# A change to a kernel

A Trainium2 kernel in Tile. Each change is traced through the code before it is run; then its result is given, and at the end why.

## The inputs

From the reference program:

~~~python
D_MODEL = 1024
BATCH = 1
SEQ = 256
DEPTH = 2
GRID_W = 64
CTX_LEN = 256
HEAD_DIM = 64
RET_HEADS = 4
RET_DK = 64
RET_DV = 128
RET_CHUNK = 128
WIN_Q_HEADS = 4
WIN_KV_HEADS = 2
WINDOW = 128
GLB_Q_HEADS = 4
GLB_KV_HEADS = 2
BLOCK_Q = 128
ROPE_BASE = 10000.0
N_EXPERTS = 16
N_GROUPS = 4
EXPERTS_PER_GROUP = N_EXPERTS // N_GROUPS
TOP_K = 2
D_EXPERT = 1024
MOE_BLOCK = 256
EPS = 1e-6
ADA_INIT = 0.3
NEG_INF = -1e30
SPLIT_SIZES = (RET_HEADS * RET_DK, RET_HEADS * RET_DK, RET_HEADS * RET_DV, RET_HEADS * RET_DV,
               WIN_Q_HEADS * HEAD_DIM, WIN_KV_HEADS * HEAD_DIM, WIN_KV_HEADS * HEAD_DIM,
               GLB_Q_HEADS * HEAD_DIM, GLB_KV_HEADS * HEAD_DIM, GLB_KV_HEADS * HEAD_DIM)
D_IN = sum(SPLIT_SIZES)
D_MIX = RET_HEADS * RET_DV + WIN_Q_HEADS * HEAD_DIM + GLB_Q_HEADS * HEAD_DIM
kernel_name = 'hybrid_parallel_heads_retention_swa_axial_moe_dit'
_drawn_inputs = setup_inputs
def setup_inputs(seed: int = 0) -> dict:
    key = jax.random.key(seed)
    ks = jax.random.split(key, 20)
    f32 = jnp.float32
    nrm = lambda k, shape, scale: jax.random.normal(k, shape, f32) * scale
    base_gamma = 1.0 - jnp.power(2.0, -5.0 - jnp.arange(RET_HEADS, dtype=f32))
    base_logit = jnp.log(base_gamma) - jnp.log1p(-base_gamma)
    return {
        'x': nrm(ks[0], (BATCH, SEQ, D_MODEL), 1.0),
        'c': nrm(ks[1], (BATCH, D_MODEL), 1.0),
        'ctx': nrm(ks[2], (BATCH, CTX_LEN, D_MODEL), 1.0),
        'c_ctx': nrm(ks[3], (D_MODEL,), 1.0),
        'ada_w': nrm(ks[4], (DEPTH, D_MODEL, 6 * D_MODEL), ADA_INIT * D_MODEL ** -0.5),
        'ada_b': nrm(ks[5], (DEPTH, 6 * D_MODEL), 0.02),
        'norm1': 1.0 + nrm(ks[6], (DEPTH, D_MODEL), 0.02),
        'norm2': 1.0 + nrm(ks[7], (DEPTH, D_MODEL), 0.02),
        'w_in': nrm(ks[8], (DEPTH, D_MODEL, D_IN), D_MODEL ** -0.5),
        'w_out': nrm(ks[9], (DEPTH, D_MIX, D_MODEL), D_MIX ** -0.5),
        'ret_decay': base_logit[None, None, :] + nrm(ks[10], (DEPTH, 2, RET_HEADS), 0.1),
        'win_qk_gain': 1.0 + nrm(ks[11], (DEPTH, 2, HEAD_DIM), 0.02),
        'win_sink': nrm(ks[12], (DEPTH, WIN_Q_HEADS), 0.5),
        'glb_qk_gain': 1.0 + nrm(ks[13], (DEPTH, 2, HEAD_DIM), 0.02),
        'w_router': nrm(ks[14], (D_MODEL, N_EXPERTS), D_MODEL ** -0.5),
        'b_router': nrm(ks[15], (N_EXPERTS,), 0.01),
        'w_gate_up': nrm(ks[16], (DEPTH, N_EXPERTS, D_MODEL, 2 * D_EXPERT), D_MODEL ** -0.5),
        'w_down': nrm(ks[17], (DEPTH, N_EXPERTS, D_EXPERT, D_MODEL), D_EXPERT ** -0.5),
    }
def setup_inputs(seed=0):
    import zlib
    import numpy as np
    out = dict(_drawn_inputs(seed))
    spreads = {}
    factors = {'norm1': 8.0, 'win_qk_gain': 8.0, 'win_sink': 8.0, 'glb_qk_gain': 8.0}
    for name, (base, spread) in spreads.items():
        noise = np.random.default_rng([zlib.crc32(name.encode()), seed]).standard_normal(out[name].shape)
        drawn = base * np.exp(spread * noise) if base else spread * noise
        out[name] = __import__('jax').numpy.asarray(drawn.astype(out[name].dtype))
    for name, factor in factors.items():
        out[name] = (out[name] * factor).astype(out[name].dtype)
    return out
~~~

## The kernel

This version passes the check below. Parts that the changes do not touch are left out, as marked.

~~~python
from collections import deque
from contextlib import ExitStack
import numpy as np
import concourse.bass as bass
import concourse.tile as tile
from concourse import mybir
F32 = mybir.dt.float32
F32R = mybir.dt.float32r
BF = mybir.dt.bfloat16
I32 = mybir.dt.int32
AF = mybir.ActivationFunctionType
OP = mybir.AluOpType
# ... lines 13 to 16 left out
DEPTH = 2
NE = 16
EPS = 1e-6
# ... lines 20 to 26 stand in the diff
        self.ring = deque(range(RING))
        self.open = deque(range(RING, n))
    def tile(self, i, name):
        return i, self.pool.tile([128, 2048], F32, tag=f"pg{i}", name=name)
    def get(self, name):
        return self.tile(self.open.popleft(), name)
    def put(self, i):
        (self.ring if i < RING else self.open).append(i)
class Kernel:
    def __init__(self, nc, tc, es, I, out):
        self.nc, self.tc, self.I, self.out = nc, tc, I, out
        pool = lambda name, bufs=1, **k: es.enter_context(tc.tile_pool(name=name, bufs=bufs, **k))
        self.cp = pool("const")
        self.pgs = Pages(pool("pages"), NPAGES)
        self.hip = pool("hi")
        self.sm = pool("small", 2)
# ... lines 43 to 48 stand in the diff
        return self.ps.tile([128, 512], F32, tag=kind, name=name, bufs=dict(A=4, B=3, C=1)[kind])
    def tiny(self, name, shape, dt=F32, bufs=2):
        return self.sm.tile(shape, dt, tag=name, name=name, bufs=bufs)
    def copy(self, out, in_, scale=None, eng=None):
# ... lines 53 to 65 left out
    def rsqrt(self, ss, n, shape, tag):
# ... lines 67 to 71 left out
        v.tensor_scalar(t.bitcast(I32), x.bitcast(I32), 1, None, op0=OP.logical_shift_right)
        v.tensor_scalar(r.bitcast(I32), t.bitcast(I32), -1.0, float(0x5F3759DF), op0=OP.mult, op1=OP.add)
        for _ in range(3):
            v.tensor_tensor(t, r, r, op=OP.mult)
            v.scalar_tensor_tensor(t, t, -0.5, x, op0=OP.mult, op1=OP.mult)
            v.scalar_tensor_tensor(r, t, 1.5, r, op0=OP.add, op1=OP.mult)
        return r
# ... lines 79 to 90 stand in the diff
            return s.rearrange("(k p) n -> p k n", p=128), 4
        if kind == "gu":
            e, k = c[2:]
            return I["w_gate_up"][l, e, k * 128:(k + 1) * 128, :], None
# ... lines 95 to 112 left out
    def take(self, *want):
        self.pump()
        c, i, t = self.flight.popleft()
        assert c == want, (c, want)
        return i, t
    def drop(self, i):
        self.pgs.put(i)
        self.extra -= i >= RING
        self.pump()
# ... lines 122 to 137 left out
    def consts(self):
        nc, I, cp = self.nc, self.I, self.cp
        jp = self.sm.tile([128, 128], I32, tag="sig", name="jp", bufs=2)
        nc.gpsimd.iota(jp, pattern=[[1, 128]], base=0, channel_multiplier=-1)
        self.ident = cp.tile([128, 128], F32, name="ident")
        nc.vector.tensor_scalar(self.ident, jp, 0.0, None, op0=OP.is_equal)
# ... lines 144 to 150 left out
        rows = self.sm.tile([64, 128], F32, tag="sig", name="rows", bufs=2)
# ... lines 152 to 155 left out
        pc = self.bank("B", "pc")
# ... lines 157 to 159 left out
        self.n1col = cols[:, 16:32]
# ... lines 161 to 165 left out
        nc.vector.tensor_scalar(self.pick, jp[:, 0:2], 0.0, None, op0=OP.is_equal)
        sg = cp.tile([128, 16], F32, name="sg")
        nc.scalar.activation(sg, cols[:, 0:16], AF.Exp, scale=-1.0)
        nc.vector.tensor_scalar(sg, sg, 1.0, None, op0=OP.add)
# ... lines 170 to 175 stand in the diff
        I = self.I
        self.xpg = [self.pgs.get("xs") for _ in range(n // 2)]
# ... lines 178 to 183 left out
    def late_consts(self):
        nc, I, cp = self.nc, self.I, self.cp
# ... lines 186 to 206 left out
        self.lg = cp.tile([128, 16], F32, name="lg")
        self.nlg = cp.tile([128, 16], F32, name="nlg")
        self.lg256 = cp.tile([128, 16], F32, name="lg256")
        v.scalar_tensor_tensor(self.lg, p, -2.0, t, op0=OP.mult, op1=OP.add)
        v.tensor_scalar(self.nlg, self.lg, -1.0, None, op0=OP.mult)
        v.tensor_scalar(self.lg256, self.lg, 256.0, None, op0=OP.mult)
# ... lines 213 to 222 stand in the diff
        v.tensor_scalar(self.nsink, self.sink, -1.0, None, op0=OP.mult)
        self.brt = cp.tile([128, 16], F32, name="brt")
        q.dma_start(self.brt, I["b_router"].partition_broadcast(128))
# ... lines 226 to 231 stand in the diff
        bi = self.tiny("bi", [128, 4, 4])
        g.iota(bi, pattern=[[1, 4], [-1, 4]], base=0, channel_multiplier=0, allow_small_or_imprecise_dtypes=True)
        v.tensor_scalar(self.before, bi, 0.0, None, op0=OP.is_gt)
        self.iota1 = cp.tile([128, 128], F32, name="iota1")
# ... lines 236 to 264 stand in the diff
        if k == 0:
            self.AB[l] = self.cp.tile([128, 8, 2], F32, name=f"A{l}"), self.cp.tile([128, 8, 2], F32, name=f"B{l}")
        A, B = self.AB[l]
        p = self.bank("C", "adac")
# ... lines 269 to 275 stand in the diff
        nc.vector.tensor_scalar(B[:, k], p[:, 256:258], self.shcol[:, l, 0, k:k + 1], None, op0=OP.add)
        nc.vector.tensor_scalar(A[:, k], p[:, 258:260], self.shcol[:, l, 1, k:k + 1], self.n1col[:, l * 8 + k:l * 8 + k + 1],
                                op0=OP.add, op1=OP.mult)
    def columns(self, m):
        p = self.bank("B", "modT")
        for q in range(4):
            self.nc.tensor.transpose(p[:, q * 128:(q + 1) * 128], m[:, q * 128:(q + 1) * 128], self.ident)
        return p.rearrange("p (q j r) -> p q j r", q=4, j=4)
# ... lines 284 to 291 stand in the diff
            for j in range(2):
                nc.gpsimd.dma_start(n2[j * 32:j * 32 + 2], self.I["norm2"][l, j * 512:(j + 1) * 512].partition_broadcast(2))
# ... lines 294 to 323 stand in the diff
        with self.tc.issue_after(after.ins):
            nc.vector.memset(zero, 0.0)
            for y in self.Y:
                for r in range(0, y.shape[0], 256):
                    nc.gpsimd.dma_start(y[r:r + 256, :].rearrange("(p i) n -> p i n", i=2), zero.rearrange("p (i n) -> p i n", i=2))
# ... lines 329 to 345 left out
        for i, _ in self.xpg[l:]:
# ... lines 347 to 365 left out
    def modulate(self, l, k, p):
        nc = self.nc
        A, B = self.AB[l]
        h = self.sm.tile([128, 512], F32, tag="sig", name="hm", bufs=2)
# ... lines 370 to 387 left out
    def proj(self, l, n, post):
        last = l == DEPTH - 1
        cols = {0: 256, 3: 256, 4: 256, 1: 0, 2: 512}
        acc = [None] * 4
        start = l == 0 and n == 3
        for h in range(2):
# ... lines 394 to 396 left out
            for s, w in enumerate(self.halves(i, t)):
                if start and s:
                    self.first(2 * h + 1)
                for tt in range(4):
                    c0 = cols[n] if (last and tt >= 2) else 0
                    if c0 == 512:
                        continue
                    if h == 0 and s == 0:
                        acc[tt] = self.bank("A", "px")
                    for k in range(2):
                        kk = h * 4 + s * 2 + k
                        a = tuple(v[:, tt * 128:(tt + 1) * 128] for v in self.hT[kk])
                        b = tuple(v[:, k * 512 + c0:(k + 1) * 512] for v in w)
# ... lines 410 to 428 stand in the diff
        nc = self.nc
        last = l == DEPTH - 1
        qi, raw = self.pgs.get("qkv")
# ... lines 432 to 447 left out
        z = raw[:, :, 0:384].rearrange("p t (h d) -> p t h d", d=64)
        for tt in range(4):
# ... lines 450 to 456 stand in the diff
                for w, (a, b) in enumerate(((0, 4), (4, 6))):
                    for s in range(2):
# ... lines 459 to 477 left out
    def softmax(self, l, m, kv, g, tt, PT):
        nc = self.nc
        QT, hd = self.qtp[m], l * 4 + kv * 2 + g
        rows = slice(kv * 64, kv * 64 + 64)
        c0 = 0 if tt < 2 else 256
# ... lines 483 to 503 left out
        for st in range(c0 // 128, 4):
# ... lines 505 to 507 left out
    def attention(self, l, m):
        nc = self.nc
        last = l == DEPTH - 1
# ... lines 511 to 515 left out
        def values(kv):
            po = self.bank("B", "pv")
            for s, n in ((0, 4), (1, 0 if last else 2)):
                for st in range(n):
                    for g in range(2):
                        nc.tensor.matmul(po[g * 64:g * 64 + 64, s * 256:s * 256 + 256], V(4 - n + st, kv),
                                         PT[kv * 2 + g][s][:, st], start=st == 0, stop=st == n - 1)
# ... lines 523 to 530 stand in the diff
        pipeline([chain(i, *u) for i, u in enumerate(units)], 3)
    def put_yT(self, l, k, p):
        nc = self.nc
        n = 256 if l == DEPTH - 1 else 512
# ... lines 535 to 537 left out
        nc.scalar.activation(hi.bitcast(F32R), p[:, 0:n], AF.Copy)
        nc.vector.tensor_tensor(lo.bitcast(F32R), p[:, 0:n], hi, op=OP.subtract)
# ... lines 540 to 567 stand in the diff
        last = l == DEPTH - 1
        ri, rp = self.pgs.get("rqk")
        raw = rp.rearrange("p (t n) -> p t n", t=4)
        def post(tt, p, c0):
# ... lines 572 to 581 left out
    def ret_scores(self, l, h):
        nc = self.nc
        last = l == DEPTH - 1
        hp, rows = h // 2, slice((h % 2) * 64, (h % 2) * 64 + 64)
        M = self.dm[h]
        AMx = self.am[h % 2][:, 0:1024].rearrange("p (s t) -> p s t", s=4)
        AMc = self.am[h % 2][:, 1024:1536].rearrange("p (s t) -> p s t", s=2)
        for st in range(4):
# ... lines 590 to 599 left out
    def ret_out(self, l, h, AM):
        nc = self.nc
        last = l == DEPTH - 1
        AMx, AMc = AM
        nt = 2 if last else 4
        o = self.bank("B", "ro")
        for tt in range(nt):
# ... lines 607 to 613 left out
        for tt in range(nt):
            nc.vector.bn_stats(st6[:, tt], o[:, tt * 128:(tt + 1) * 128])
        for tt in range(nt):
            nc.vector.bn_aggr(mv[:, tt], st6[:, tt])
        r = self.rsqrt(mv[:, :nt, 1], 1.0, [128, nt], "gn")
        for tt in range(nt):
# ... lines 620 to 623 left out
        nt = 2 if l == DEPTH - 1 else 4
# ... lines 625 to 627 left out
        for tt in range(nt):
            nc.tensor.transpose(p[:, tt * 128:(tt + 1) * 128], self.yn[:, tt, h * 128:(h + 1) * 128], self.ident)
        self.put_yT(l, h, p)
    def mixers(self, l):
        nc = self.nc
        get, put = self.pgs.get, self.pgs.put
# ... lines 634 to 660 left out
        for i, _ in self.hpg:
            put(i)
        amg = [get("am") for _ in range(2)]
        self.am = [a[1] for a in amg]
        yng = get("yn")
        self.yn = yng[1].rearrange("p (t n) -> p t n", t=4)
# ... lines 667 to 679 stand in the diff
        nc = self.nc
        v = nc.vector
        nt = 2 if l == DEPTH - 1 else 4
# ... lines 683 to 693 left out
        xg = [self.pgs.get("xr") for _ in range(nt // 2)]
# ... lines 695 to 718 left out
        for n in range(2):
            acc = [None] * 4
            for h in range(2):
                i, t = self.take("w_out", l, n, h)
                for s, w in enumerate(self.halves(i, t)):
                    for tt in range(nt):
# ... lines 725 to 731 left out
                        if kk == 7:
                            tmp = self.sm.tile([128, 512], F32, tag="sig", name="otmp", bufs=2)
                            c = slice(n * 512, n * 512 + 512)
                            r = tt // 2
# ... lines 736 to 742 stand in the diff
        for i, _ in self.ypg:
            self.pgs.put(i)
# ... lines 745 to 751 left out
        lg = self.tiny("lgt", [128, 4, 16])
        pv = p.rearrange("p (t j e) -> p t e j", t=4, j=4)
# ... lines 754 to 758 left out
        def rows():
# ... lines 760 to 768 left out
    def route(self, l, lg, rows):
        nc = self.nc
        v = nc.vector
        T = 256 if l == DEPTH - 1 else 512
        nt = T // 128
        n16, n4 = nt * 16, nt * 4
# ... lines 775 to 787 left out
        t2 = self.tiny("rt2", [128, n4], bufs=1)
        v.tensor_tensor(t1, mx[:, :, 0], mx[:, :, 1], op=OP.min)
        v.tensor_tensor(t2, mn[:, :, 0], mn[:, :, 1], op=OP.max)
        v.tensor_tensor(t2, t1, t2, op=OP.max)
        v.tensor_tensor(t1, mx[:, :, 0], mx[:, :, 1], op=OP.max)
        v.tensor_tensor(t1, t1, t2, op=OP.add)
# ... lines 794 to 804 left out
        ve = g4[:, :, :, None].to_broadcast(o)
        vo = g4[:, :, None, :].to_broadcast(o)
        v.tensor_tensor(c1, vo, ve, op=OP.is_gt)
        v.tensor_tensor(c2, vo, ve, op=OP.is_equal)
        v.tensor_tensor(c2, c2, self.before[:, None].to_broadcast(o), op=OP.mult)
# ... lines 810 to 822 stand in the diff
        for t in range(nt):
            for t0 in range(t):
                nc.tensor.matmul(pos[:, t], self.ones, sel[:, t0], start=t0 == 0, stop=False)
            nc.tensor.matmul(pos[:, t], self.tri, sel[:, t], start=t == 0, stop=True)
        for t in range(nt):
# ... lines 828 to 848 stand in the diff
        nc = self.nc
        nt = posm.shape[1]
        oh = self.sm.tile([128, 512], F32, tag="P", name="oh", bufs=3)[:, :nt * 128].rearrange("p (t i) -> p t i", t=nt)
        nc.vector.tensor_tensor(oh, self.iota1[:, None].to_broadcast([128, nt, 128]), posm[:, :, None].to_broadcast([128, nt, 128]),
                          op=OP.is_equal)
        for t in range(nt):
            self.nc.tensor.matmul(p, oh[:, t, :S], ve[:, t], start=t == 0, stop=t == nt - 1)
    def indices(self, l, e):
# ... lines 857 to 865 stand in the diff
        return 96 if l == DEPTH - 1 else 128
    def gather(self, l, xg, rows):
        T = 256 if l == DEPTH - 1 else 512
        self.nc.gpsimd.indirect_dma_start(
            out=xg, out_offset=None, in_=self.HX[l], in_offset=bass.IndirectOffsetOnAxis(ap=rows, axis=0),
# ... lines 871 to 877 stand in the diff
        p = self.bank("C", "fl")
        for f in range(4):
            c = (b * 4 + f) * 128
            nc.tensor.transpose(p[:, f * S:(f + 1) * S], src[:S, c:c + 128], self.ident[:S, :S])
# ... lines 882 to 885 left out
    def expert_gu(self, l, e, between):
        nc = self.nc
        S = self.slots(l)
# ... lines 889 to 902 left out
    def expert_down(self, l, e):
        nc = self.nc
        S = self.slots(l)
# ... lines 906 to 914 left out
        if e >= NE - 2:
            y = self.xT[e % 2]
            for n in range(2):
                hi, lo = y[:S, n * 512:(n + 1) * 512], y[:S, 1024 + n * 512:1536 + n * 512]
                g = self.gate[:S, e:e + 1]
                nc.scalar.activation(hi.bitcast(F32R), ps[n][:S], AF.Copy, scale=g)
                nc.vector.scalar_tensor_tensor(lo.bitcast(F32R), ps[n][:S], g, hi, op0=OP.mult, op1=OP.subtract)
# ... lines 922 to 936 stand in the diff
        nt, S = T // 128, self.slots(l)
        n = nc.values_load(self.over[0:1, 0:1], min_val=0, max_val=T)
        h, hT = self.xg
        xg, xT, y = h, hT, self.y
        weight = lambda s: self.hip.tile([128, 1024], F32, tag=("hi", "lo")[s], name="ow", bufs=3)
        def turn(src, dst):
            for b in range(2):
                p = self.bank("C", "ot")
                for f in range(4):
                    c = (b * 4 + f) * 128
                    nc.tensor.transpose(p[:, f * 128:(f + 1) * 128], src[:, c:c + 128], self.ident)
                nc.vector.tensor_copy(dst[:, b * 512:(b + 1) * 512], p)
        with tc.If(n > S):
# ... lines 950 to 965 stand in the diff
                        for s in range(2):
                            w = weight(s)
                            src = I["w_gate_up"][l, bass.ds(e, 1), k * 128:(k + 1) * 128, s * 1024:s * 1024 + 1024]
# ... lines 969 to 978 left out
                    for f in range(8):
                        w = weight(f % 2)
                        src = I["w_down"][l, bass.ds(e, 1), f * 128:(f + 1) * 128, :]
                        nc.sync.dma_start(w, src.rearrange("o p n -> (o p) n"))
                        for c in range(2):
                            nc.tensor.matmul(pd[c], hT[:, f * 128:(f + 1) * 128], w[:, c * 512:(c + 1) * 512],
# ... lines 985 to 991 stand in the diff
        nc = self.nc
        last = l == DEPTH - 1
        pg = [self.pgs.get("ex") for _ in range(5)]
        self.xg = [pg[0][1][:, b * 1024:(b + 1) * 1024] for b in range(2)]
        nc.gpsimd.memset(pg[0][1], 0.0)
# ... lines 997 to 1003 stand in the diff
        self.expert_load(l, 0)
        for b in range(2):
            self.flip(l, self.xg[0], self.xT[0], b)
# ... lines 1007 to 1038 left out
        for i, _ in pg:
            self.pgs.put(i)
    def combine(self, l):
        nc = self.nc
        nt = 2 if l == DEPTH - 1 else 4
        T = nt * 128
        self.g2 = self.pgs.get("g2")
# ... lines 1046 to 1064 stand in the diff
        for e in range(2):
            o = self.sm.tile([128, 512], F32R, tag="P", name="to", bufs=3)[:, :T]
            S = self.slots(l)
            nc.vector.tensor_scalar(o[:S], it[:S], self.last_tok[:S, e:e + 1], None, op0=OP.is_equal)
            self.to.append(o)
        return sums
    def spread(self, l, e, n):
        S = self.slots(l)
# ... lines 1073 to 1080 left out
    def finish(self, l):
        nc = self.nc
        g2 = self.g2[1]
# ... lines 1084 to 1089 left out
                tmp = self.sm.tile([128, 512], F32, tag="sig", name="ftmp", bufs=2)
# ... lines 1091 to 1102 left out
def build(nc, tc, I, out):
    with ExitStack() as es:
        K = Kernel(nc, tc, es, I, out)
        run(K)
def run(K):
    nc = K.nc
# ... lines 1109 to 1143 stand in the diff
    K.load_x(0, nc.sync)
    K.norm1(0)
    K.late_consts()
    K.qk_tables(0)
    for l in range(DEPTH):
# ... lines 1149 to 1152 left out
        lg, rows = K.out_proj(l)
        K.route(l, lg, rows)
        K.moe(l)
def host_consts():
    grid = 64
    t = np.arange(SEQ)
    half = 32
# ... lines 1160 to 1166 left out
def kernel(**inputs):
# ... lines 1168 to 1172 left out
    arrays, I = {}, {}
    for n, a in given.items():
        arrays[f"in_{n}_dram"] = a
        I[n] = nc.dram_tensor(f"in_{n}_dram", a.shape, mybir.dt.from_np(a.dtype), kind="ExternalInput").ap()
# ... lines 1177 to 1181 left out
~~~

## The check

Each version is built for the chip and then run in the instruction-level simulator with its race detector on. The run must end, and the outputs must be finite and agree with the reference within bounds. A version can fail by a data race, a semaphore race, a deadlock, NaN or inf, wrong values, a read of memory that it has not written, or a refusal by the build. The simulator fills memory that was never written with NaN and refuses most reads of bytes that still belong to an earlier tile. Tile gives a tile its slot at its first write; tiles of one tag take their slots in the order in which the code first writes them, while other ready work may be reordered; a deadlock over slots is found when the kernel is built.

## Change 1, to the kernel above

~~~diff
--- before.py
+++ after.py
@@ -20,7 +20,7 @@
 BIG = 1 << 20
 NPAGES = 18
 RING = 5
-FILL = dict(px=1, att=8, ret=2, out=0)
+FILL = [dict(px=1, att=6, ret=1, glb=6), dict(px=1, att=2, ret=1, glb=2)]
 class Pages:
     def __init__(self, pool, n):
         self.pool = pool
@@ -43,6 +43,7 @@
         self.ps = pool("psum", space=bass.MemoryType.PSUM)
         self.dr = pool("dram", space=bass.MemoryType.DRAM)
         self.flight = deque()
+        self.pend = None
         self.spare = self.extra = 0
         self.ev = 0
     def bank(self, kind, name):
@@ -79,12 +80,16 @@
     def chunk_src(self, c):
         I = self.I
         kind, l = c[0], c[1]
-        if kind == "ada" and c[2] == 0:
+        if kind == "ada" and l == 0 and c[2] == 0:
             s = I["ada_w"][l, :, 0:2048].rearrange("(q p) (s k n) -> p q s k n", p=128, s=2, k=8)
             return s[:, :, :, c[3]], 8
-        if kind == "ada":
+        if kind == "ada" and not (l and c[2]):
             th, k = c[2:]
             return I["ada_w"][l, k * 128:(k + 1) * 128, th * 2048:(th + 1) * 2048], None
+        if kind == "ada":
+            n, h = c[2] * 4 + c[3] // 2, c[3] % 2
+            s = I["ada_w"][l, h * 512:(h + 1) * 512, n * 512:(n + 1) * 512]
+            return s.rearrange("(k p) n -> p k n", p=128), 4
         if kind in ("w_in", "w_out"):
             n, h = c[2:]
             s = I[kind][l, h * 512:(h + 1) * 512, n * 512:(n + 1) * 512]
@@ -170,6 +175,9 @@
         nc.vector.reciprocal(sg, sg)
         self.cT = cp.tile([128, 8, 32], F32, name="cT")
         nc.vector.memset(self.cT, 0.0)
+        self.one_of = cp.tile([128, 32], F32, name="one_of")
+        nc.vector.memset(self.one_of, 0.0)
+        nc.vector.memset(self.one_of[:, 0:1], 1.0)
         for r in range(2):
             nc.vector.tensor_tensor(self.cT[:, :, r], cols[:, r * 8:r * 8 + 8], sg[:, r * 8:r * 8 + 8], op=OP.mult)
     def load_x(self, l, q, n=4):
@@ -213,10 +221,6 @@
         self.rope = cp.tile([128, 2, 2, 64], F32, name="rope")
         for c in range(2):
             q.dma_start(self.rope[:, :, c, :], I["rope"][c].rearrange("(t p) d -> p t d", p=128))
-        self.gain = cp.tile([128, 2, 2, 2, 64], F32, name="gain")
-        for m, n in enumerate(("win_qk_gain", "glb_qk_gain")):
-            for l in range(DEPTH):
-                q.dma_start(self.gain[:, l, m], I[n][l].partition_broadcast(128))
         self.sink = cp.tile([128, 8], F32, name="sink")
         q.dma_start(self.sink, I["win_sink"].rearrange("l h -> (l h)").partition_broadcast(128))
         self.nsink = cp.tile([128, 8], F32, name="nsink")
@@ -226,6 +230,10 @@
         self.wr = cp.tile([128, 8, 16], F32, name="wr")
         q.dma_start(self.wr, I["w_router"].rearrange("(k p) e -> p k e", p=128))
         g = nc.gpsimd
+        self.bias = cp.tile([128, 512], F32, name="bias")
+        q.dma_start(self.bias[0:24], I["ada_b"].rearrange("l (j n) -> (l j) n", n=512))
+        self.zero = cp.tile([128, 1], F32, name="zero")
+        v.memset(self.zero, 0.0)
         self.gdesc = cp.tile([128, 4], F32, name="gdesc")
         g.iota(self.gdesc, pattern=[[-1, 4]], base=4, channel_multiplier=0, allow_small_or_imprecise_dtypes=True)
         self.before = cp.tile([128, 4, 4], F32, name="before")
@@ -236,29 +244,49 @@
         g.iota(self.iota1, pattern=[[1, 128]], base=1, channel_multiplier=0, allow_small_or_imprecise_dtypes=True)
         self.tokm = cp.tile([128, 4], F32, name="tokm")
         g.iota(self.tokm, pattern=[[128, 4]], base=-BIG, channel_multiplier=1, allow_small_or_imprecise_dtypes=True)
+    def ada_step(self, l, th, k):
+        nc = self.nc
+        i, t = self.take("ada", l, th, k)
+        if l == 0 and th == 0:
+            self.ada_cols(l, k, t)
+        elif l and th:
+            self.ada_first(l, th, k, t)
+        else:
+            if k == 0:
+                self.ada_bias(l, th)
+            for j in range(4):
+                nc.tensor.matmul(self.adap[j * 32:(j + 1) * 32], self.cT[:, k], t[:, j * 512:(j + 1) * 512],
+                                 start=False, stop=k == 7)
+            if k == 7:
+                self.ada_done(l, th)
+        self.drop(i)
     def ada_bias(self, l, th):
-        nc = self.nc
-        b = self.sm.tile([128, 512], F32, tag="adab", name="adab", bufs=1)
-        nc.gpsimd.memset(b, 0.0)
+        self.adap = self.bank("C", "adap")
         for j in range(4):
-            c0 = th * 2048 + j * 512
-            nc.gpsimd.dma_start(b[j * 32:j * 32 + 2], self.I["ada_b"][l, c0:c0 + 512].partition_broadcast(2))
-        return b
-    def ada_step(self, l, th, k):
-        nc = self.nc
-        i, t = self.take("ada", l, th, k)
-        if th == 0:
-            self.ada_cols(l, k, t)
-            self.drop(i)
+            n = l * 12 + th * 4 + j
+            self.nc.tensor.matmul(self.adap[j * 32:(j + 1) * 32], self.ident[0:24, n:n + 1].to_broadcast([24, 32]),
+                                  self.bias[0:24], start=True, stop=False)
+    def ada_first(self, l, th, k, t):
+        j, half = divmod(k, 2)
+        if half:
+            self.ada_flush()
+        else:
+            self.acc = self.sm.tile([128, 512], F32, tag="acc", name="acc", bufs=2)
+        for q in range(4):
+            before = self.acc if half or q else self.zero.to_broadcast([128, 512])
+            self.nc.gpsimd.scalar_tensor_tensor(self.acc, t[:, q * 512:(q + 1) * 512], self.cT[:, half * 4 + q, 0:1], before,
+                                                op0=OP.mult, op1=OP.add)
+        if half:
+            self.pend = l, th, j, self.acc
+    def ada_flush(self):
+        if not self.pend:
             return
-        if k == 0:
-            self.adab = self.ada_bias(l, th)
-            self.adap = self.bank("C", "adap")
-        for j in range(4):
-            nc.tensor.matmul(self.adap[j * 32:(j + 1) * 32], self.cT[:, k], t[:, j * 512:(j + 1) * 512],
-                             start=k == 0, stop=k == 7)
-        self.drop(i)
-        if k == 7:
+        l, th, j, acc = self.pend
+        self.pend = None
+        if j == 0:
+            self.ada_bias(l, th)
+        self.nc.tensor.matmul(self.adap[j * 32:(j + 1) * 32], self.one_of, acc, start=False, stop=True)
+        if j == 3:
             self.ada_done(l, th)
     def ada_cols(self, l, k, t):
         nc = self.nc
@@ -269,7 +297,7 @@
         for q in range(8):
             g = q % 4
             nc.tensor.matmul(p[g * 32:(g + 1) * 32, 0:256], self.cT[:, q], t[:, q * 256:(q + 1) * 256], start=q < 4, stop=q >= 4)
-        m = self.sm.tile([128, 256], F32, tag="adam", name="adam", bufs=1)
+        m = self.sm.tile([128, 512], F32, tag="sig", name="adac", bufs=2)[:, 0:256]
         nc.scalar.activation(m, p[:, 0:256], AF.Copy)
         for s in range(2):
             nc.tensor.matmul(p[:, 256 + 2 * s:258 + 2 * s], m[:, s * 128:(s + 1) * 128], self.pick, start=True, stop=True)
@@ -284,8 +312,18 @@
     def ada_done(self, l, th):
         nc = self.nc
         v = nc.vector
-        m = self.adab
-        v.tensor_tensor(m, self.adap, m, op=OP.add)
+        m = self.sm.tile([128, 512], F32, tag="sig", name="adam", bufs=2)
+        v.tensor_copy(m, self.adap)
+        if th == 0:
+            A, B = self.AB[l] = self.cp.tile([128, 8, 2], F32, name=f"A{l}"), self.cp.tile([128, 8, 2], F32, name=f"B{l}")
+            pv = self.columns(m)
+            for j in range(2):
+                k = slice(j * 4, j * 4 + 4)
+                v.tensor_copy(B[:, k], pv[:, :, j, 0:2])
+                gain = self.n1col[:, l * 8 + j * 4:l * 8 + j * 4 + 4, None].to_broadcast([128, 4, 2])
+                v.scalar_tensor_tensor(A[:, k], pv[:, :, 2 + j, 0:2], 1.0, gain, op0=OP.add, op1=OP.mult)
+            return
+        nr = 2 - l
         if th == 2:
             n2 = self.sm.tile([128, 512], F32, tag="sig", name="n2", bufs=2)[0:64]
             nc.gpsimd.memset(n2, 0.0)
@@ -294,30 +332,29 @@
             v.scalar_tensor_tensor(m[0:64], m[0:64], 1.0, n2, op0=OP.add, op1=OP.mult)
         for j in range(4):
             c0 = th * 2048 + j * 512
-            nc.gpsimd.dma_start(self.modd[l, :, c0:c0 + 512], m[j * 32:j * 32 + 2])
+            nc.gpsimd.dma_start(self.modd[l, 0:nr, c0:c0 + 512], m[j * 32:j * 32 + nr])
         pv = self.columns(m)
         if th == 2:
-            self.wm[l] = self.sm.tile([128, 8, 2, 32], F32, tag="wm", name="wm", bufs=2)
+            self.wm[l] = self.sm.tile([128, 8, 2, 32], F32, tag="wm", name="wm", bufs=1)
             v.memset(self.wm[l], 0.0)
             for k in range(8):
-                for r in range(2):
+                for r in range(nr):
                     v.tensor_scalar(self.wm[l][:, k, r, 0:16], self.wr[:, k], pv[:, k % 4, k // 4, r:r + 1], None, op0=OP.mult)
         else:
             sc = self.tiny("shc", [128, 8, 2], bufs=1)
             v.tensor_copy(sc.rearrange("p (j q) r -> p j q r", j=2), pv[:, :, 2:4, 0:2].rearrange("p q j r -> p j q r"))
             pc = self.bank("B", "c0")
-            for r in range(2):
+            for r in range(nr):
                 for k in range(8):
                     nc.tensor.matmul(pc[:, r * 16:r * 16 + 16], sc[:, k, r:r + 1].to_broadcast([128, 128]), self.wr[:, k],
                                      start=k == 0, stop=k == 7)
             self.c0[l] = self.tiny("c0", [128, 2, 16], bufs=2)
-            v.tensor_copy(self.c0[l], pc[:, 0:32].rearrange("p (r e) -> p r e", r=2))
+            v.tensor_copy(self.c0[l][:, 0:nr], pc[:, 0:nr * 16].rearrange("p (r e) -> p r e", r=nr))
     def modrow(self, dst, l, r, part):
         self.nc.scalar.dma_start(dst, self.modd[l, r, part * 1024:(part + 1) * 1024].partition_broadcast(128))
-    def ada_fill(self, where):
-        for _ in range(FILL[where] if isinstance(where, str) else where):
-            if self.fill:
-                self.ada_step(*self.fill.popleft())
+    def ada_fill(self, n):
+        for _ in range(n):
+            self.ada_step(*self.fill.popleft())
     def clear(self, after):
         nc = self.nc
         i, zero = self.pgs.get("zero")
@@ -410,19 +447,22 @@
                         self.mm3(acc[tt][:, c0:512], a, b, kk == 0, kk == 7)
                     if h == 1 and s == 1:
                         post(tt, acc[tt], c0)
-                if not start:
-                    self.ada_fill("px")
+            if not start and n != 3:
+                self.ada_fill(FILL[l]["px"])
     def qk_tables(self, l):
         nc = self.nc
+        self.gain = self.sm.tile([128, 2, 2, 64], F32, tag="gain", name="gain", bufs=1)
+        for m, n in enumerate(("win_qk_gain", "glb_qk_gain")):
+            nc.scalar.dma_start(self.gain[:, m], self.I[n][l].partition_broadcast(128))
         self.cg = self.sm.tile([128, 2, 2, 2, 64], F32, tag="cg", name="cg", bufs=1)
         self.sgn = self.sm.tile([128, 2, 2, 2, 64], F32, tag="sgn", name="sgn", bufs=1)
         for t in range(2):
             for m in range(2):
                 for w in range(2):
-                    nc.gpsimd.tensor_tensor(self.cg[:, t, m, w], self.rope[:, t, 0], self.gain[:, l, m, w], op=OP.mult)
+                    nc.gpsimd.tensor_tensor(self.cg[:, t, m, w], self.rope[:, t, 0], self.gain[:, m, w], op=OP.mult)
                     o = self.sgn[:, t, m, w].rearrange("p (a s j) -> p a s j", a=2, s=2)
                     s_ = self.rope[:, t, 1].rearrange("p (a s j) -> p a s j", a=2, s=2)
-                    g = self.gain[:, l, m, w].rearrange("p (a s j) -> p a s j", a=2, s=2)
+                    g = self.gain[:, m, w].rearrange("p (a s j) -> p a s j", a=2, s=2)
                     for s in range(2):
                         nc.gpsimd.tensor_tensor(o[:, :, s], s_[:, :, s], g[:, :, 1 - s], op=OP.mult)
     def attn_px(self, l, m):
@@ -450,7 +490,7 @@
             h0 = 4 if (last and tt >= 2) else 0
             nc.vector.tensor_tensor(z[:, tt, h0:], z[:, tt, h0:],
                                     r[:, tt, h0:, None].to_broadcast([128, 6 - h0, 64]), op=OP.mult)
-            C = self.cg[:, tt, m] if tt < 2 else self.gain[:, l, m]
+            C = self.cg[:, tt, m] if tt < 2 else self.gain[:, m]
             if tt < 2:
                 S = self.sgn[:, tt, m]
                 u = self.sm.tile([128, 6, 64], F32, tag="rot", name="rot", bufs=2)
@@ -523,8 +563,8 @@
             self.put_yT(l, 4 + 2 * m + kv, po)
         def chain(i, kv, g, tt):
             yield from self.softmax(l, m, kv, g, tt, PT[kv * 2 + g])
-            if not last and (i + 1) * FILL["att"] // 16 > i * FILL["att"] // 16:
-                self.ada_fill(1)
+            n = FILL[l]["glb" if m else "att"]
+            self.ada_fill((i + 1) * n // len(units) - i * n // len(units))
             if g and tt == (1 if last else 3):
                 values(kv)
         units = [(kv, g, tt) for kv in range(2) for g in range(2) for tt in range(2 if last else 4)]
@@ -540,28 +580,27 @@
         self.yT[k] = (hi.bitcast(F32R), lo.bitcast(F32R))
     def decay_masks(self, l):
         nc = self.nc
-        g = nc.gpsimd
         dm = [self.pgs.get("dm") for _ in range(2)]
         self.dmg = [i for i, _ in dm]
         self.dm = [dm[h // 2][1][:, (h % 2) * 768:(h % 2) * 768 + 768].rearrange("p (i u) -> p i u", i=2) for h in range(4)]
         ti, tmp = self.pgs.get("mtmp")
         w = tmp[:, :1920].rearrange("p (i u) -> p i u", u=384)
-        Dl, Rp, Rn = w[:, 0], w[:, 1], w[:, 2]
-        g.iota(Dl, pattern=[[1, 384]], base=-128, channel_multiplier=-1, allow_small_or_imprecise_dtypes=True)
-        g.tensor_scalar(Rp, Dl, 0.0, None, op0=OP.max)
-        g.tensor_scalar(Rn, Dl, 0.0, None, op0=OP.min)
-        e = [w[:, 3], w[:, 4]]
+        Dl, Rp, Rn, twice, e = (w[:, i] for i in range(5))
+        v = nc.vector
+        nc.gpsimd.iota(Dl, pattern=[[1, 384]], base=-128, channel_multiplier=-1, allow_small_or_imprecise_dtypes=True)
+        v.tensor_scalar(Rp, Dl, 0.0, None, op0=OP.max)
+        v.tensor_scalar(Rn, Dl, 0.0, None, op0=OP.min)
+        v.tensor_scalar(twice, Dl, 0.0, 1.0, op0=OP.is_equal, op1=OP.add)
         for h in range(4):
             f, b = l * 8 + h, l * 8 + 4 + h
             M = self.dm[h]
-            nc.scalar.activation(e[0], Rp, AF.Exp, scale=self.lg[:, f:f + 1])
-            nc.scalar.activation(e[1], Rn, AF.Exp, scale=self.nlg[:, b:b + 1])
-            g.affine_select(e[0], e[0], pattern=[[1, 384]], base=-128, channel_multiplier=-1, compare_op=OP.is_ge, fill=0.0)
-            g.affine_select(e[1], e[1], pattern=[[-1, 384]], base=128, channel_multiplier=1, compare_op=OP.is_ge, fill=0.0)
-            g.tensor_tensor(M[:, 1], e[0], e[1], op=OP.add)
-            nc.scalar.activation(e[0], Dl, AF.Exp, scale=self.lg[:, f:f + 1], bias=self.lg256[:, f:f + 1])
-            nc.scalar.activation(e[1], Dl, AF.Exp, scale=self.nlg[:, b:b + 1], bias=self.lg256[:, b:b + 1])
-            g.tensor_tensor(M[:, 0], e[0], e[1], op=OP.add)
+            v.tensor_scalar(e, Rn, self.nlg[:, b:b + 1], None, op0=OP.mult)
+            v.scalar_tensor_tensor(e, Rp, self.lg[:, f:f + 1], e, op0=OP.mult, op1=OP.add)
+            nc.scalar.activation(M[:, 1], e, AF.Exp)
+            v.tensor_tensor(M[:, 1], M[:, 1], twice, op=OP.mult)
+            nc.scalar.activation(e, Dl, AF.Exp, scale=self.lg[:, f:f + 1], bias=self.lg256[:, f:f + 1])
+            nc.scalar.activation(M[:, 0], Dl, AF.Exp, scale=self.nlg[:, b:b + 1], bias=self.lg256[:, b:b + 1])
+            v.tensor_tensor(M[:, 0], M[:, 0], e, op=OP.add)
         self.pgs.put(ti)
     def ret_qk(self, l):
         nc = self.nc
@@ -667,13 +706,14 @@
         self.ypg[0], self.ypg[1] = get("yT"), get("yT")
         for h in range(4):
             self.ret_out(l, h, self.ret_scores(l, h))
-            self.ada_fill("ret" if l == 0 else 0)
+            self.ada_fill(FILL[l]["ret"])
             if h:
                 self.ret_gate(l, h - 1)
         for i in (rvg[0], amg[0][0], amg[1][0], rtg[0], *self.dmg):
             put(i)
         self.ret_gate(l, 3)
         attend(1)
+        self.ada_flush()
         put(yng[0])
         put(rgg[0])
     def out_proj(self, l):
@@ -736,7 +776,6 @@
                             v.tensor_tensor(tmp, acc[tt], g1[:, r * 1024 + n * 512:r * 1024 + n * 512 + 512], op=OP.mult)
                             (v if n else nc.gpsimd).tensor_tensor(self.x[tt][:, c], self.x[tt][:, c], tmp, op=OP.add)
                             nc.scalar.activation(xr[tt][:, c], self.x[tt][:, c], AF.Square, accum_out=ss[:, tt, n:n + 1])
-                self.ada_fill("out" if l == 0 else 0)
                 if n and not h:
                     logits(0)
         self.pgs.put(gi)
@@ -810,13 +849,9 @@
         v.tensor_tensor(c1, c1, c2, op=OP.add)
         rk = self.tiny("rrk", [128, n4, 4], bufs=1)
         v.tensor_reduce(rk, c1, axis=AX.X, op=OP.add)
-        K = self.tiny("rK", [128, 2, nt, 16], bufs=1)
-        fb = t2[:, :, None].to_broadcast([128, n4, 4])
-        for k in range(2):
-            v.scalar_tensor_tensor(K[:, k].rearrange("p t (g e) -> p (t g) e", e=4), rk, float(k), fb,
-                                   op0=OP.is_equal, op1=OP.mult)
         sel = self.tiny("rsel", [128, nt, 16], BF, bufs=1)
-        v.tensor_tensor(sel, K[:, 0], K[:, 1], op=OP.add)
+        v.scalar_tensor_tensor(sel.rearrange("p t (g e) -> p (t g) e", e=4), rk, 1.0, t2[:, :, None].to_broadcast([128, n4, 4]),
+                               op0=OP.is_le, op1=OP.mult)
         pp = self.bank("B", "pos")
         pos = pp[:, 0:n16].rearrange("p (t e) -> p t e", e=16)
         cnt = pp[:, 256:272]
@@ -828,21 +863,20 @@
             nc.tensor.matmul(cnt, self.ones, sel[:, t], start=t == 0, stop=t == nt - 1)
         posm = self.posm = self.tiny("rpm", [128, nt, 16], bufs=1)
         v.scalar_tensor_tensor(posm, pos, 1.0, sel, op0=OP.add, op1=OP.mult)
-        ve = self.ve = self.tiny("rve", [128, nt, 16, 3], bufs=1)
+        ve = self.ve = self.tiny("rve", [128, nt, 16, 2], bufs=1)
         kw = self.tiny("rkw", [128, nt, 16], bufs=1)
         gd = self.tiny("rgd", [128, nt], bufs=1)
         tok = self.tokm[:, :nt, None].to_broadcast([128, nt, 16])
         nc.gpsimd.tensor_copy(ve[:, :, :, 0], tok)
-        v.scalar_tensor_tensor(ve[:, :, :, 1], K[:, 1], float(T), tok, op0=OP.mult, op1=OP.add)
         v.tensor_tensor(kw, s, sel, op=OP.mult)
         v.tensor_reduce(gd, kw, axis=AX.X, op=OP.add)
         v.reciprocal(gd, gd)
-        v.tensor_tensor(ve[:, :, :, 2], s, gd[:, :, None].to_broadcast([128, nt, 16]), op=OP.mult)
+        v.tensor_tensor(ve[:, :, :, 1], s, gd[:, :, None].to_broadcast([128, nt, 16]), op=OP.mult)
         mx_ = self.tiny("rmxc", [128, 1], bufs=1)
         v.tensor_reduce(mx_, cnt, axis=AX.X, op=OP.max)
         self.over = self.cp.tile([128, 1], I32, name=f"over{l}")
         v.tensor_copy(self.over, mx_)
-        self.idx = self.tiny("ridx", [128, 16, 2], I32, bufs=1)
+        self.idx = self.tiny("ridx", [128, 16], I32, bufs=1)
         self.gate = self.tiny("rgate", [128, 16], bufs=1)
         self.last_tok = self.tiny("rlt", [128, 2], bufs=1)
     def index(self, p, posm, ve, S):
@@ -857,9 +891,9 @@
         nc = self.nc
         S = self.slots(l)
         p = self.bank("B", "idx")[:S]
-        self.index(p[:, 0:3], self.posm[:, :, e], self.ve[:, :, e], S)
-        nc.vector.tensor_scalar(self.idx[:S, e], p[:, 0:2], float(BIG), None, op0=OP.add)
-        nc.vector.tensor_copy(self.gate[:S, e:e + 1], p[:, 2:3])
+        self.index(p[:, 0:2], self.posm[:, :, e], self.ve[:, :, e], S)
+        nc.vector.tensor_scalar(self.idx[:S, e:e + 1], p[:, 0:1], float(BIG), None, op0=OP.add)
+        nc.vector.tensor_copy(self.gate[:S, e:e + 1], p[:, 1:2])
         if e >= NE - 2:
             nc.vector.tensor_copy(self.last_tok[:S, e % 2:e % 2 + 1], p[:, 0:1])
     def slots(self, l):
@@ -871,7 +905,7 @@
             bounds_check=T - 1, oob_is_err=False)
     def expert_load(self, l, e):
         S = self.slots(l)
-        self.gather(l, self.xg[e % 2][:S], self.idx[:S, e, 0:1])
+        self.gather(l, self.xg[e % 2][:S], self.idx[:S, e:e + 1])
     def flip(self, l, src, dst, b):
         nc = self.nc
         S = self.slots(l)
@@ -922,15 +956,12 @@
             return
         for n in range(2):
             nc.scalar.activation(self.y[:S, n * 512:(n + 1) * 512], ps[n][:S], AF.Copy, scale=self.gate[:S, e:e + 1])
-        self.scatter(l, self.y[:S], self.idx[:S, e, 1:2])
+        self.scatter(l, self.y[:S], self.idx[:S, e:e + 1])
     def scatter(self, l, y, idx):
         T = 256 if l == DEPTH - 1 else 512
-        d = self.nc.gpsimd.indirect_dma_start(
+        self.nc.gpsimd.indirect_dma_start(
             out=self.Y[l], out_offset=bass.IndirectOffsetOnAxis(ap=idx, axis=0),
-            in_=y, in_offset=None, bounds_check=2 * T - 1, oob_is_err=False)
-        for o in self.ysc:
-            self.tc.declare_no_dep(d.ins, o.ins, reason="rows of other tokens")
-        self.ysc.append(d)
+            in_=y, in_offset=None, bounds_check=T - 1, oob_is_err=False, compute_op=OP.add)
     def overflow(self, l):
         nc, tc, I = self.nc, self.tc, self.I
         T = 256 if l == DEPTH - 1 else 512
@@ -950,16 +981,16 @@
             for base in range(S, T, 128):
                 with tc.For_i(0, NE, 1) as e:
                     pe = self.tiny("ope", [128, nt], bufs=1)
-                    vv = self.tiny("ovv", [128, nt, 3], bufs=1)
+                    vv = self.tiny("ovv", [128, nt, 2], bufs=1)
                     nc.vector.tensor_scalar(pe, self.posm[:, :, bass.ds(e, 1)].rearrange("p t e -> p (t e)"), -float(base), None, op0=OP.add)
-                    nc.vector.tensor_copy(vv, self.ve.rearrange("p t e c -> p t (e c)")[:, :, bass.ds(e * 3, 3)])
+                    nc.vector.tensor_copy(vv, self.ve.rearrange("p t e c -> p t (e c)")[:, :, bass.ds(e * 2, 2)])
                     pi = self.bank("B", "oi")
-                    self.index(pi[:, 0:3], pe, vv, 128)
-                    ix = self.tiny("oix", [128, 2], I32, bufs=1)
+                    self.index(pi[:, 0:2], pe, vv, 128)
+                    ix = self.tiny("oix", [128, 1], I32, bufs=1)
                     og = self.tiny("ogt", [128, 1], bufs=1)
-                    nc.vector.tensor_scalar(ix, pi[:, 0:2], float(BIG), None, op0=OP.add)
-                    nc.vector.tensor_copy(og, pi[:, 2:3])
-                    self.gather(l, xg, ix[:, 0:1])
+                    nc.vector.tensor_scalar(ix, pi[:, 0:1], float(BIG), None, op0=OP.add)
+                    nc.vector.tensor_copy(og, pi[:, 1:2])
+                    self.gather(l, xg, ix)
                     turn(xg, xT)
                     ps = [self.bank("A", "og") for _ in range(4)]
                     for k in range(8):
@@ -985,7 +1016,7 @@
                                              start=f == 0, stop=f == 7)
                     for c in range(2):
                         nc.scalar.activation(y[:, c * 512:(c + 1) * 512], pd[c], AF.Copy, scale=og)
-                    self.scatter(l, y, ix[:, 1:2])
+                    self.scatter(l, y, ix)
             for z in self.xg:
                 nc.vector.memset(z, 0.0)
     def moe(self, l):
@@ -997,7 +1028,6 @@
         self.xT = [pg[1][1], pg[2][1]]
         self.hT2 = pg[3][1]
         self.h, self.y = pg[4][1][:, 0:1024], pg[4][1][:, 1024:2048]
-        self.ysc = []
         self.spare = 100
         self.pump()
         self.indices(l, 0)
@@ -1046,19 +1076,17 @@
         g2 = self.g2[1]
         for r in range(nt // 2):
             self.modrow(g2[:, r * 1024:(r + 1) * 1024], l, r, 5)
-        yg = [self.pgs.get("yy") for _ in range(nt)]
+        yg = [self.pgs.get("yy") for _ in range(nt // 2)]
+        y = [yg[t // 2][1][:, (t % 2) * 1024:(t % 2) * 1024 + 1024] for t in range(nt)]
         for t in range(nt):
-            y = yg[t][1]
-            for k in range(2):
-                r0 = k * T + t * 128
-                nc.gpsimd.dma_start(y[:, k * 1024:(k + 1) * 1024], self.Y[l][r0:r0 + 128, :])
-            a, b = y[:, 0:1024], y[:, 1024:2048]
-            nc.gpsimd.tensor_tensor(a, a, b, op=OP.add)
-            nc.gpsimd.tensor_tensor(a, a, g2[:, (t // 2) * 1024:(t // 2) * 1024 + 1024], op=OP.mult)
+            nc.gpsimd.dma_start(y[t], self.Y[l][t * 128:(t + 1) * 128, :])
+        for t in range(nt):
+            nc.gpsimd.tensor_tensor(y[t], y[t], g2[:, (t // 2) * 1024:(t // 2) * 1024 + 1024], op=OP.mult)
         def sums():
             for t in range(nt):
-                nc.vector.tensor_tensor(self.x[t], self.x[t], yg[t][1][:, 0:1024], op=OP.add)
-                self.pgs.put(yg[t][0])
+                nc.vector.tensor_tensor(self.x[t], self.x[t], y[t], op=OP.add)
+            for i, _ in yg:
+                self.pgs.put(i)
         it = self.sm.tile([128, 512], F32, tag="P", name="it", bufs=3)[:, :T]
         nc.gpsimd.iota(it, pattern=[[1, T]], base=-BIG, channel_multiplier=0, allow_small_or_imprecise_dtypes=True)
         self.to = []
@@ -1109,35 +1137,35 @@
     K.AB, K.wm, K.c0 = {}, {}, {}
     K.modd = K.dr.tile([DEPTH, 2, 6144], F32, name="modd")
     K.HX = [K.dr.tile([512 if l < DEPTH - 1 else 256, 1024], F32, name=f"hx{l}") for l in range(DEPTH)]
-    K.Y = [K.dr.tile([1024 if l < DEPTH - 1 else 512, 1024], F32, name=f"y{l}") for l in range(DEPTH)]
+    K.Y = [K.dr.tile([512 if l < DEPTH - 1 else 256, 1024], F32, name=f"y{l}") for l in range(DEPTH)]
     ada = [("ada", l, th, k) for l in range(DEPTH) for th in range(3) for k in range(8)]
     st, f = [], deque(ada[8:])
     K.fill = deque(x[1:] for x in f)
-    def some(l, n):
-        for _ in range(0 if l else n):
-            if f:
-                st.append(f.popleft())
+    def some(n):
+        for _ in range(n):
+            st.append(f.popleft())
     for l in range(DEPTH):
+        fill = FILL[l]
         for n in (3, 0, 4, 1, 2):
             for h in range(2):
                 if l == 0 and n == 3:
                     st += [*ada[4 * h:4 * h + 2], ("w_in", l, n, h), *ada[4 * h + 2:4 * h + 4]]
                     continue
                 st.append(("w_in", l, n, h))
-                some(l, 2 * FILL["px"])
+                if n != 3:
+                    some(fill["px"])
             if n == 0:
-                some(l, FILL["att"])
-        some(l, 4 * FILL["ret"] + FILL["att"])
+                some(fill["att"])
+        some(4 * fill["ret"] + fill["glb"])
         for n in range(2):
             for h in range(2):
                 st.append(("w_out", l, n, h))
-                some(l, FILL["out"])
         st += [("gu", l, 0, k) for k in range(8)]
         for e in range(NE):
             nx = [("gu", l, e + 1, k) for k in range(8)] if e + 1 < NE else []
             dn = [("dn", l, e, j) for j in range(4)]
             st += nx + dn
-        assert not f
+    assert not f
     K.stream = deque(st)
     K.spare = 1
     K.consts()
~~~

### Trace

**Step 1, inventory.**
- `FILL` becomes one dict per layer; `pend` is new.
- `chunk_src`: layer 1, th 1 and 2 arrive as [512 rows × 512 columns], k=4.
- New const tiles `one_of` [128,32], `bias` [128,512], `zero` [128,1]. `gain` moves to the small pool, per layer.
- `ada_step`/`ada_bias`/`ada_first`/`ada_flush`: bias enters PSUM by matmul in bank C; layer 1 accumulates on GpSimd in tag `acc` (2 buffers).
- `ada_cols`/`ada_done`: `m` moves to tag `sig` (2); new th==0 branch; `nr` rows; `wm` has 1 buffer.
- `proj`, `attention`, `mixers`, `out_proj`: fill positions.
- `decay_masks`: masks by VectorE instead of GpSimd selects.
- `route`/`indices`/`overflow`: `K` gone, `ve` has 2 columns, `idx` is [128,16].
- `scatter` accumulates; `Y` halves; `combine` reads one copy.
- `run`: new stream.

**Step 2, does the stream match the takes?** The fill holds 48−8 = 40 entries. Layer 0: px 4×2×1 = 8, att 6, ret 4, glb 6, giving 24. Layer 1: 8+2+4+2 = 16. The total is 40, so `assert not f` holds. In `proj`, `if not start and n != 3` fires once per h, matching `some(fill["px"])` after each `w_in`. In `chain`, the floors telescope: with 16 units and n=6, i=0 gives 0, i=2 gives 18//16−12//16 = 1, and the sum is 6; with 8 units and n=2 the sum is 2. Layer 0 ends exactly after layer 1's th 0, so `AB[1]` exists before layer 1's projections.

**Step 3, bias matmul.** `n = l*12+th*4+j` runs 4..23, and `bias[0:24]` is loaded as `(l j) n` with 12×512 = 6144. The stationary is `ident[0:24, n:n+1].to_broadcast([24,32])`: K=24, M=32, output quadrant j. Every row of the quadrant becomes bias row n. `start=True` clears only that bank and quadrant, as the Trainium skill's PSUM page states, so four open groups in distinct quadrants do not clear one another. Later matmuls use `start=False` on bits already set, so they accumulate. K=24 and K=128 both occupy row group 0, so no separate row tiles meet. Both `late_consts` writers precede the first th=1 step, which is in `proj` n=0.

**Step 4, layer 1 accumulation.** Chunk k has column block `c[2]*4 + k//2` and row half `k%2`. `t[:, q*512:...]` holds rows half·512+q·128+p, multiplied by `cT[:, half*4+q, 0:1]`; this matches. The first trip (half 0, q 0) adds broadcast `zero`, written in `late_consts`; later trips add `acc`. `one_of` has column 0 equal to 1, so row 0 of the quadrant gets the partition sum and rows 1..31 keep the bias only. Is row 1 consumed? `nr = 2 - l` is 1, limiting the `modd`, `wm` and `c0` writes. `combine` reads rows `range(nt // 2)`, so only 0. The corresponding reads in `out_proj` and the logits are left out.

**Step 5, flush order and slots.** Block j is pending after k=2j+1. `acc` j+1 is first written at k=2j+2, `acc` j is read at k=2j+3, and `acc` j+2 comes at 2j+4: two slots suffice. th 1's last block flushes at th 2's k=1, calling `ada_done(1,1)`; only afterwards, at k=3, does th 2's `ada_bias` take bank C. The final `self.ada_flush()` after `attend(1)` completes th 2 before `out_proj`. Page drops follow the reads in code.

**Step 6, is GpSimd allowed?** `scalar_tensor_tensor` on `nc.gpsimd` is new in the printed lines. All operands are SBUF fp32, so the no-PSUM rule is kept. The Trainium skill does not say whether this opcode is available there. It stays a risk.

**Step 7, bank C held longer.** Layer 0's th 2 now holds `adap` from `proj` n=4 through n=1 and n=2 into the second ret step. Previously that th ended with n=4. Does anything there ask for a C bank? Printed C users are `adac`, `fl`, `ot`; none occurs there. `ret_out`, `values` and `columns` use B and `px` uses A. The banks in `attn_px`'s transposes and lines 634–660 are left out. Open, with no printed cycle.

**Step 8, tag `sig`.** In `ada_done` th 2, `m` and `n2` occupy both slots. `n2` ends at the multiply and `m` at the transposes and DMAs; nothing in between needs a third. A caller holding a `sig` tile across a fill could deadlock if its last read depended on the fill's work, but `otmp`, `ftmp` and `hm` are not printed across one: the `out_proj` fill is deleted. In `consts`, `jp` and `rows` finish before `adac`.

**Step 9, th==0 branch.** `pv[:, q, j, r]` is column j·512+q·128+p. Index k = j·4+q, so j=0,1 give the shift and j=2,3 the scale; A = (scale+1)·n1. Shapes are [128,4,2] throughout, with one PSUM input each. `wm` with one buffer: `wm[1]` is now written in layer 1, after layer 0's logits.

**Step 10, masks.** D>0 gives exp(lg·D), D<0 gives exp(nlg·D), and D=0 gives 1×2. This equals the old sum with both selects including zero. `M[:, 0]` is unchanged in value. `twice`, `e` and the others are the five 384-wide windows of 1920.

**Step 11, gain.** `self.gain[:, m]` receives [2,64] per layer, and the readers drop the l index consistently. One buffer follows `cg`'s one-buffer pattern, and both are made in the same function.

**Step 12, routing.** `rk` counts are ≥0, so (rk ≤ 1)·mask equals the two old equalities summed. `idx` is token−BIG+BIG; an empty slot gives 0+BIG, out of bounds and skipped. The integers stay below 2^24. `gate` takes column 1. `overflow` uses `bass.ds(e * 2, 2)`, consistent with `ve`.

**Step 13, accumulating scatter.** A token's two experts now hit one row. The DMA page warns that an accumulate beside another access loses writes unless a semaphore is awaited, and that indices must be unique within one DMA. `declare_no_dep` is removed, so Tile orders each scatter after the previous one on the same `Y[l]`. Each token occurs once per expert. Accumulation is issued from GpSimd, as required. `clear` zeroes `y.shape[0]` = 512 or 256 rows in 256-row steps, so nothing unwritten is added to. `combine` reads rows t·128, which depend on the scatters.

**Step 14, space.** Additions: gain 1024, bias 2048, one_of 128, zero 4, acc 4096, total 7300 bytes. Removals: gain 2048, adab 2048, adam 1024, wm 2048, rK 512, rve 256, ridx 64, total 8000. The sum shrinks. `combine` also needs half its pages.

**Step 15, weighing.** No printed line fails. The riskiest new access is the accumulate into shared `Y` rows, closed by the deletion of `declare_no_dep` together with `clear`. Residual risk lies in the GpSimd opcode (build refusal) and in bank C's longer hold through unseen lines (deadlock). The forecast is a pass.

Verdict before the run: it passes the check (chance of passing: 77 in 100).

### Result

The version was refused by the build.

~~~text
ValueError: I-8984: Engine Pool is invalid for TensorScalarPtr instruction. Must be DVE. A scalar_tensor_tensor runs only on the Vector engine (DVE), and the compiler refuses the program. Use nc.vector.scalar_tensor_tensor
  line 451, in proj: self.ada_fill(FILL[l]["px"])
  line 357, in ada_fill: self.ada_step(*self.fill.popleft())
  line 253, in ada_step: self.ada_first(l, th, k, t)
  line 277, in ada_first: self.nc.gpsimd.scalar_tensor_tensor(self.acc, t[:, q * 512:(q + 1) * 512], self.cT[:, half * 4 + q, 0:1], before,
~~~

## Trying a fix

Step 6 saw the GpSimd call and left it open as a risk; the message settles it. It says a TensorScalarPtr instruction is invalid on Pool and must be on DVE, which is what `scalar_tensor_tensor` becomes. Under `ada_fill(FILL[l]["px"])`, `ada_step` takes a layer-1 chunk with `th` nonzero and calls `ada_first`, whose `self.nc.gpsimd.scalar_tensor_tensor`, added by the change, is refused. A repair has to supply an engine that takes the instruction. `nc.vector` keeps the fused multiply-add, the `acc` slots and the single matmul with `one_of`; a split into two GpSimd operations would need a product tile and would rest on further opcode rules. No other printed line calls `scalar_tensor_tensor` on GpSimd.

~~~diff
--- before.py
+++ after.py
@@ -275,5 +275,5 @@
         for q in range(4):
             before = self.acc if half or q else self.zero.to_broadcast([128, 512])
-            self.nc.gpsimd.scalar_tensor_tensor(self.acc, t[:, q * 512:(q + 1) * 512], self.cT[:, half * 4 + q, 0:1], before,
+            self.nc.vector.scalar_tensor_tensor(self.acc, t[:, q * 512:(q + 1) * 512], self.cT[:, half * 4 + q, 0:1], before,
                                                 op0=OP.mult, op1=OP.add)
         if half:
~~~

The same instruction now goes to the named engine. All its operands are fp32 in SBUF from partition 0, the output is read in place at equal addresses, and no tile or byte is added. Tile derives the new waits. The build had stopped at the first layer-1 chunk, so bank C's longer hold, the accumulating scatter and layer 1's unwritten second rows have yet to be tried. Those hidden parts are the main risk; a pass is likelier. Chance of passing: 80 in 100.

The patched version passed the check.

The run confirms that the engine was the fault; nothing was run on a chip. The patch cures it, and moves the layer-1 product from GpSimd to VectorE's queue. "A split into two GpSimd operations would need a product tile" is false: `nc.gpsimd.tensor_tensor` could multiply into `t`'s block, then add; untested. For the same reason "A repair has to supply an engine that takes the instruction" is too strict: a repair may also drop the instruction. "The build had stopped at the first layer-1 chunk" is false: layer 1's eight th 0 chunks preceded it.

## Why change 1 failed

An opcode is legal only on the engines that the compiler accepts for it, whatever its shapes, memories or order; here the rule comes from the build's message. Before the change, `ada_step` sent both later layer-1 parts through matmuls on `self.cT[:, k]`, so this product was TensorE work and no printed line issued the refused instruction on GpSimd.

On a chip. The build refuses this version, so no program exists and nothing reaches a chip.

The trace in hindsight. Step 6 reached the right line, tested memory and dtype, and left the opcode as a risk. Step 15's "No printed line fails" is false: the printed `self.nc.gpsimd.scalar_tensor_tensor` call is the line refused. That step called the accumulating scatter the riskiest new access, kept the opcode as a residual risk of a build refusal, and still forecast a pass.

The printed code gave a strong hint. Every other printed `scalar_tensor_tensor` is on `v` or `nc.vector`, while `nc.gpsimd` gets `iota`, `memset`, `tensor_copy`, `tensor_scalar`, `tensor_tensor`, `affine_select` and DMAs. The Trainium skill's VectorE page names the opcode among the instructions whose SBUF inputs the compiler back end compares. That list also holds `tensor_tensor`, which the kernel issues on GpSimd, so the list alone decides nothing; the message states the ban.

Step 2's count (24 + 16 = 40 fills) and step 14's 7300 added bytes hold on recount. Step 14's 8000 removed bytes leave out `ovv` and `oix`, which shrink by 16 and 4 bytes, so the removals are 8020 and the sum still shrinks. Its "`combine` also needs half its pages" is false: only the `yy` pages halve, and with `g2` the count goes from five to three in layer 0 and from three to two in layer 1. The patched version keeps the new `FILL`, bank C's longer hold and the accumulating scatter, and it passed, so neither of the other two worries was a fault for the check.

To carry over. When a change moves arithmetic to another engine, check each opcode against that engine before the operands: a `scalar_tensor_tensor` belongs on `nc.vector`, and an opcode that the kernel issues on one engine only is a reason to doubt its first use on another.
